# A change to a kernel

A Trainium2 kernel in Tile for eight cores. Each change is traced through the code before it is run; then its result is given, and at the end why.

## The inputs

From the reference program:

~~~python
D_MODEL = 1024
BATCH = 1
SEQ = 1024
DEPTH = 2
MIX_WIDTH = D_MODEL
LRU_WIDTH = MIX_WIDTH // 2
LRU_HEADS = 8
LRU_HEAD_DIM = LRU_WIDTH // LRU_HEADS
LRU_CONV_WIDTH = 4
LRU_C = 8.0
SB_HEADS = 8
SB_HEAD_DIM = (MIX_WIDTH - LRU_WIDTH) // SB_HEADS
SB_WIDTH = SB_HEADS * SB_HEAD_DIM
Q_BLOCK = 128
IN_PROJ_WIDTH = 2 * LRU_WIDTH + 3 * SB_WIDTH
CONF_WIDTH = D_MODEL
CONF_CONV_WIDTH = 31
D_FF = 4 * D_MODEL
RMS_EPS = 1e-6
LN_EPS = 1e-5
N_EVEN = (DEPTH + 1) // 2
N_ODD = DEPTH // 2
kernel_name = "hybrid_rglru_stickbreak_conformer_trunk"
~~~

The reference program's inputs, by name, type and shape, before any split over the cores:

~~~text
x: bfloat16 [1, 1024, 1024]
ev_norm_g: bfloat16 [1, 1024]
ev_w_in: bfloat16 [1, 1024, 2560]
ev_conv_w: bfloat16 [1, 4, 512]
ev_conv_b: bfloat16 [1, 512]
ev_gate_a_w: bfloat16 [1, 8, 64, 64]
ev_gate_a_b: bfloat16 [1, 512]
ev_gate_x_w: bfloat16 [1, 8, 64, 64]
ev_gate_x_b: bfloat16 [1, 512]
ev_lam: bfloat16 [1, 512]
ev_w_out: bfloat16 [1, 1024, 1024]
od_norm_g: bfloat16 [1, 1024]
od_pw1_w: bfloat16 [1, 1024, 2048]
od_pw1_b: bfloat16 [1, 2048]
od_dw_w: bfloat16 [1, 31, 1024]
od_dw_b: bfloat16 [1, 1024]
od_ln_g: bfloat16 [1, 1024]
od_ln_b: bfloat16 [1, 1024]
od_pw2_w: bfloat16 [1, 1024, 1024]
od_pw2_b: bfloat16 [1, 1024]
mlp_norm_g: bfloat16 [2, 1024]
mlp_w1: bfloat16 [2, 1024, 4096]
mlp_w2: bfloat16 [2, 4096, 1024]
final_g: bfloat16 [1024]
~~~

## The kernel

This version passes the check below.

~~~python
from concourse import mybir
import concourse.bass as bass
from concourse.kernels.custom_comms.mesh import tile_mesh_allgather_device, tile_mesh_alltoall_device
A8 = ("core_a", "core_b", "hbm")
RG = [list(range(8))]
AL = mybir.AluOpType
AF = mybir.ActivationFunctionType
AX = mybir.AxisListType
BF = mybir.dt.bfloat16
F32 = mybir.dt.float32
I32 = mybir.dt.int32
NEG = -30000.0
def input_shard_spec():
    return {
        "ev_conv_w": (None, None, A8), "ev_conv_b": (None, A8),
        "ev_gate_a_w": (None, A8, None, None), "ev_gate_x_w": (None, A8, None, None),
        "ev_gate_a_b": (None, A8), "ev_gate_x_b": (None, A8), "ev_lam": (None, A8),
        "od_dw_w": (None, None, A8), "od_dw_b": (None, A8),
        "mlp_w1": (None, None, A8), "mlp_w2": (None, A8, None),
    }
def kernel(tc, ins, outs):
    nc = tc.nc
    out = outs[0]
    V, S, T, G, D = nc.vector, nc.scalar, nc.tensor, nc.gpsimd, nc.sync
    pid = nc.partition_id()
    x = ins["x"][0]
    with tc.sbuf_pool(name="const", bufs=1) as cp, \
            tc.sbuf_pool(name="work", bufs=2) as wp, \
            tc.psum_pool(name="psum", bufs=1) as pp:
        def big(name):
            return pp.tile([128, 512], F32, name=name, tag="big", bufs=5)
        def small(shape, dt, name):
            return pp.tile(shape, dt, name=name, tag="small", bufs=2)
        def ct(shape, dt, name):
            return cp.tile(shape, dt, name=name)
        idb = ct([128, 128], BF, "idb")
        G.memset(idb[:], 0.0)
        G.affine_select(out=idb[:], in_=idb[:], compare_op=AL.not_equal, fill=1.0, base=0, pattern=[[-1, 128]], channel_multiplier=1)
        idf = ct([128, 128], F32, "idf")
        G.memset(idf[:], 0.0)
        G.affine_select(out=idf[:], in_=idf[:], compare_op=AL.not_equal, fill=1.0, base=0, pattern=[[-1, 128]], channel_multiplier=1)
        mhalf = ct([128, 4], F32, "mhalf")
        V.memset(mhalf[:], -0.5)
        ones = ct([128, 128], BF, "ones")
        V.memset(ones[:], 1.0)
        onesf = ct([128, 128], F32, "onesf")
        V.memset(onesf[:], 1.0)
        low = ct([128, 128], BF, "low")
        G.affine_select(out=low[:], in_=ones[:], compare_op=AL.is_gt, fill=0.0, base=0, pattern=[[-1, 128]], channel_multiplier=1)
        mneg = ct([128, 128], BF, "mneg")
        zero = ct([128, 128], BF, "zero")
        V.memset(zero[:], 0.0)
        G.affine_select(out=mneg[:], in_=zero[:], compare_op=AL.is_gt, fill=NEG, base=0, pattern=[[1, 128]], channel_multiplier=-1)
        xt = [wp.tile([128, 4, 1024], BF, name=f"xt{h}", tag="exB", bufs=2) for h in range(2)]
        def load_x(h):
            for j in range(4):
                r0 = 512 * h + 128 * j
                D.dma_start(out=xt[h][:, j, :], in_=x[r0:r0 + 128, :])
        rowg = ct([8, 128], BF, "rowg")
        rows = ct([8, 128], BF, "rows")
        V.memset(rows[:], 0.0)
        rowb = ct([96, 128], BF, "rowb")
        wi = ct([128, 8, 5, 64], BF, "wi")
        w_in = ins["ev_w_in"][0].rearrange("(k p) f -> p k f", p=128)
        D.dma_start(out=rowg[:], in_=ins["ev_norm_g"][0].rearrange("(k p) -> k p", p=128))
        load_x(0)
        for pos, seg in enumerate((1, 0, 2, 3, 4)):
            (S if pos < 2 else G).dma_start(out=wi[:, :, pos, :], in_=w_in[:, :, bass.ds(pid * 64 + 512 * seg, 64)])
        D.dma_start(out=rows[0:4, 0:64], in_=ins["ev_conv_w"][0])
        D.dma_start(out=rows[4:5, 0:64], in_=ins["ev_conv_b"][:, :])
        D.dma_start(out=rows[5:6, 0:64], in_=ins["ev_gate_a_b"][:, :])
        D.dma_start(out=rows[5:6, 64:128], in_=ins["ev_gate_x_b"][:, :])
        D.dma_start(out=rows[6:7, 0:64], in_=ins["ev_lam"][:, :])
        gw = ct([64, 128], BF, "gw")
        D.dma_start(out=gw[:, 0:64], in_=ins["ev_gate_a_w"][0, 0])
        D.dma_start(out=gw[:, 64:128], in_=ins["ev_gate_x_w"][0, 0])
        load_x(1)
        D.dma_start(out=rowb[0:1, :], in_=ins["od_pw1_b"][:, bass.ds(pid * 128, 128)])
        D.dma_start(out=rowb[1:2, :], in_=ins["od_pw1_b"][:, bass.ds(pid * 128 + 1024, 128)])
        D.dma_start(out=rowb[2:3, :], in_=ins["od_dw_b"][:, :])
        D.dma_start(out=rowb[3:34, :], in_=ins["od_dw_w"][0])
        gr = {"ev": 8}
        r0 = 34
        for nm, ap in (("m0", ins["mlp_norm_g"][0]), ("od", ins["od_norm_g"][0]),
                       ("m1", ins["mlp_norm_g"][1]), ("lg", ins["od_ln_g"][0]), ("lb", ins["od_ln_b"][0]),
                       ("pb", ins["od_pw2_b"][0]), ("fg", ins["final_g"])):
            D.dma_start(out=rowb[r0:r0 + 8, :], in_=ap.rearrange("(k p) -> k p", p=128))
            gr[nm] = 32 + r0
            r0 += 8
        wo = cp.tile([128, 8, 1024], BF, name="wo", tag="wo")
        for q in range(4):
            for hf in range(2):
                D.dma_start(out=wo[64 * hf:64 * hf + 64, 2 * q:2 * q + 2], in_=ins["ev_w_out"][0][512 * hf + 128 * q:512 * hf + 128 * q + 128, :].rearrange("(r p) f -> p r f", p=64))
        pw1 = ct([128, 8, 2, 128], BF, "pw1")
        pw2 = ct([128, 8, 1024], BF, "pw2")
        w1 = [ct([128, 8, 512], BF, "w1_0")]
        w2 = [ct([128, 4, 1024], BF, "w2_0")]
        def load_mlp(l):
            s1 = ins["mlp_w1"][l].rearrange("(k p) f -> p k f", p=128)
            s2 = ins["mlp_w2"][l].rearrange("(k p) f -> p k f", p=128)
            for q in range(4):
                D.dma_start(out=w1[l][:, 2 * q:2 * q + 2], in_=s1[:, 2 * q:2 * q + 2])
            for q in range(4):
                D.dma_start(out=w2[l][:, q:q + 1], in_=s2[:, q:q + 1])
        load_mlp(0)
        pw = ins["od_pw1_w"][0].rearrange("(k p) f -> p k f", p=128)
        for s in range(2):
            D.dma_start(out=pw1[:, :, s, :], in_=pw[:, :, bass.ds(pid * 128 + 1024 * s, 128)])
        p2 = ins["od_pw2_w"][0].rearrange("(k p) f -> p k f", p=128)
        for q in range(8):
            D.dma_start(out=pw2[:, q:q + 1], in_=p2[:, q:q + 1])
        vec = ct([128, 128], F32, "vec")
        warm = ct([1, 1], F32, "warm")
        S.activation(out=warm[:], in_=onesf[0:1, 0:1], func=AF.Square)
        gps = small([128, 8], BF, "gps")
        T.transpose(gps[:], rowg[:], idb[0:8, 0:8])
        V.tensor_copy(vec[:, 8:16], gps[:])
        def vec_early():
            vps = small([128, 8], BF, "vps")
            T.transpose(vps[:], rows[:], idb[0:8, 0:8])
            V.tensor_copy(vec[:, 0:8], vps[:])
        def rsqrt(v, shape, name):
            y = wp.tile(shape, F32, name=name + "y")
            t = wp.tile(shape, F32, name=name + "t")
            V.tensor_scalar(out=t[:].bitcast(I32), in0=v.bitcast(I32), scalar1=1, scalar2=None, op0=AL.logical_shift_right)
            V.tensor_scalar(out=y[:].bitcast(I32), in0=t[:].bitcast(I32), scalar1=-1.0, scalar2=1597463007.0, op0=AL.mult, op1=AL.add)
            for _ in range(3):
                V.tensor_tensor(out=t[:], in0=y[:], in1=y[:], op=AL.mult)
                V.scalar_tensor_tensor(out=t[:], in0=t[:], scalar=-0.5, in1=v, op0=AL.mult, op1=AL.mult)
                V.scalar_tensor_tensor(out=y[:], in0=t[:], scalar=1.5, in1=y[:], op0=AL.add, op1=AL.mult)
            return y
        def vec_late():
            vps2 = small([128, 96], BF, "vps2")
            T.transpose(vps2[:, 0:90], rowb[0:90, :], idb[0:90, 0:90])
            V.tensor_copy(vec[:, 32:122], vps2[:, 0:90])
            V.tensor_scalar(out=bg2[:], in0=vc(33), scalar1=0.5, scalar2=None, op0=AL.mult)
        def vc(i, n=1):
            return vec[:, i:i + n]
        wprep = cp.tile([128, 4608], BF, name="wprep", tag="wprep")
        whi = wprep[:, 0:2560].rearrange("p (k s f) -> p k s f", k=8, s=5)
        wlo = wprep[:, 2560:4608].rearrange("p (k s f) -> p k s f", k=8, s=4)
        def w_hi(p0, p1, act, ks=range(8)):
            for k in ks:
                if act:
                    S.activation(out=whi[:, k, p0:p1], in_=wi[:, k, p0:p1], func=AF.Copy, scale=vc(8 + k))
                else:
                    V.tensor_scalar(out=whi[:, k, p0:p1], in0=wi[:, k, p0:p1], scalar1=vc(8 + k), scalar2=None, op0=AL.mult)
        def w_lo(p0, p1, eng):
            for k in range(8):
                eng.scalar_tensor_tensor(out=wlo[:, k, p0:p1], in0=wi[:, k, p0:p1], scalar=vc(8 + k), in1=whi[:, k, p0:p1], op0=AL.mult, op1=AL.subtract)
        c8 = ct([128, 4], F32, "c8")
        bg2 = ct([128, 1], F32, "bg2")
        def prep_c8():
            S.activation(out=c8[:, 0:1], in_=vc(6), func=AF.Softplus, scale=-1.0)
            V.tensor_scalar(out=c8[:, 1:2], in0=c8[:, 0:1], scalar1=4.0, scalar2=None, op0=AL.mult)
            V.tensor_scalar(out=c8[:, 2:3], in0=c8[:, 0:1], scalar1=-4.0, scalar2=None, op0=AL.mult)
            V.tensor_scalar(out=c8[:, 3:4], in0=vc(5), scalar1=0.5, scalar2=None, op0=AL.mult)
        xr = [ct([128, 8, 64], F32, f"xr{h}") for h in range(2)]
        xT = [wp.tile([128, 8, 512], BF, name=f"xT{h}", tag="exA", bufs=2) for h in range(2)]
        qT = [ct([64, 512], BF, f"qT{h}") for h in range(2)]
        kT = [ct([64, 512], BF, f"kT{h}") for h in range(2)]
        vt = [ct([128, 4, 64], BF, f"vt{h}") for h in range(2)]
        xe = [ct([128, 515], F32, f"xe{h}") for h in range(2)]
        V.memset(xe[0][:, 0:3], 0.0)
        hs = [ct([64, 512], F32, f"hs{h}") for h in range(2)]
        Y = [ct([128, 8, 64], BF, f"Y{h}") for h in range(2)]
        sss = {}
        def tr_x(h, j):
            tp = small([128, 8, 128], BF, "tp")
            for k in range(8):
                T.transpose(tp[:, k, :], xt[h][:, j, k * 128:(k + 1) * 128], idb[:])
            V.tensor_copy(xT[h][:, :, j * 128:(j + 1) * 128], tp[:])
        def stats(h):
            ss = sss[h] = wp.tile([128, 4], F32, name="ss")
            for j in range(4):
                junk = wp.tile([128, 1024], BF, name="junk", tag="t2k", bufs=8)
                S.activation(out=junk[:], in_=xt[h][:, j, :], func=AF.Square, accum_out=ss[:, j:j + 1])
        rss, rbs = {}, {}
        def rstd(h):
            ss = sss[h]
            G.tensor_scalar(out=ss[:], in0=ss[:], scalar1=1.0 / 1024, scalar2=1e-6, op0=AL.mult, op1=AL.add)
            rs = rss[h] = wp.tile([128, 4], F32, name="rs")
            G.tensor_tensor(out=rs[:], in0=ss[:], in1=mhalf[:], op=AL.pow)
            dgs4 = []
            for j in range(4):
                dg = wp.tile([128, 128], F32, name="dgr", bufs=4)
                V.tensor_scalar(out=dg[:], in0=idf[:], scalar1=rs[:, j:j + 1], scalar2=None, op0=AL.mult)
                dgs4.append(dg)
            yield
            rp = big("rp")
            for j in range(4):
                T.matmul(rp[:, j * 128:(j + 1) * 128], lhsT=onesf[:], rhs=dgs4[j][:], start=True, stop=True)
            rbs[h] = wp.tile([128, 512], F32, name="rb")
            S.copy(rbs[h][:], rp[:])
        def two(h, name, s0):
            p = big(name)
            for i, w in enumerate((whi, wlo)):
                for k in range(8):
                    T.matmul(p[:], lhsT=w[:, k, s0:s0 + 2, :].rearrange("p a b -> p (a b)"), rhs=xT[h][:, k, :],
                             start=(i == 0 and k == 0), stop=(i == 1 and k == 7))
                yield p
        def proj_pr(h):
            for pr in two(h, "pr", 0):
                yield
            if h == 1:
                V.tensor_copy(xe[1][:, 0:3], xe[0][:, 512:515])
            V.tensor_tensor(out=xe[h][:, 3:515], in0=pr[:], in1=rbs[h][:], op=AL.mult)
        def proj_qkv(h):
            rb = rbs[h]
            for qk in two(h, "qk", 2):
                yield
            V.tensor_tensor(out=qT[h][:], in0=qk[0:64, :], in1=rb[0:64, :], op=AL.mult)
            V.tensor_tensor(out=kT[h][:], in0=qk[64:128, :], in1=rb[64:128, :], op=AL.mult)
            vp = small([128, 4, 64], F32, "vp")
            for j in range(4):
                for k in range(8):
                    T.matmul(vp[:, j, :], lhsT=xT[h][:, k, j * 128:(j + 1) * 128], rhs=whi[:, k, 4, :], start=(k == 0), stop=(k == 7))
            V.tensor_tensor(out=vt[h][:], in0=vp[:], in1=rss[h][:].unsqueeze(2).broadcast_to([128, 4, 64]), op=AL.mult)
            V.tensor_copy(xr[h][:], xT[h][:, :, bass.ds(pid * 64, 64)])
        xcs = {}
        def lru_conv(h):
            xc = xcs[h] = wp.tile([64, 512], F32, name="xcf", tag="t2k", bufs=8)
            V.tensor_scalar(out=xc[:], in0=xe[h][0:64, 0:512], scalar1=vec[0:64, 0:1], scalar2=vec[0:64, 4:5], op0=AL.mult, op1=AL.add)
            for k in range(1, 4):
                V.scalar_tensor_tensor(out=xc[:], in0=xe[h][0:64, k:k + 512], scalar=vec[0:64, k:k + 1], in1=xc[:], op0=AL.mult, op1=AL.add)
        def lru_a(h):
            xc = xcs[h]
            ge = wp.tile([64, 512], F32, name="ge", tag="t2k", bufs=8)
            S.activation(out=ge[:], in_=xe[h][64:128, 3:515], func=AF.Gelu_apprx_tanh)
            xb = wp.tile([64, 512], BF, name="xcb", tag="t1k", bufs=4)
            V.tensor_copy(xb[:], xc[:])
            gt = big("gt")
            T.matmul(gt[:], lhsT=gw[:], rhs=xb[:], start=True, stop=True)
            tr = wp.tile([64, 512], F32, name="tr", tag="t2k", bufs=8)
            S.activation(out=tr[:], in_=gt[0:64, :], func=AF.Tanh, scale=0.5, bias=c8[0:64, 3:4])
            ti = wp.tile([64, 512], F32, name="ti", tag="t2k", bufs=8)
            S.activation(out=ti[:], in_=gt[64:128, :], func=AF.Tanh, scale=0.5, bias=c8[64:128, 3:4])
            th = wp.tile([64, 512], F32, name="th", tag="t2k", bufs=8)
            S.activation(out=th[:], in_=tr[:], func=AF.Tanh, scale=c8[0:64, 1:2], bias=c8[0:64, 1:2])
            V.scalar_tensor_tensor(out=ti[:], in0=ti[:], scalar=1.0, in1=xc[:], op0=AL.add, op1=AL.mult)
            yield
            a = wp.tile([64, 512], F32, name="a", tag="t2k", bufs=8)
            S.activation(out=a[:], in_=tr[:], func=AF.Exp, scale=c8[0:64, 2:3], bias=c8[0:64, 2:3])
            w = wp.tile([64, 512], F32, name="w", tag="t2k", bufs=8)
            V.tensor_tensor(out=w[:], in0=a[:], in1=a[:], op=AL.mult)
            V.scalar_tensor_tensor(out=w[:], in0=w[:], scalar=1.0, in1=th[:], op0=AL.add, op1=AL.mult)
            yield
            S.activation(out=w[:], in_=w[:], func=AF.Sqrt, scale=0.25)
            V.tensor_tensor(out=w[:], in0=w[:], in1=ti[:], op=AL.mult)
            V.tensor_tensor_scan(out=hs[h][:], data0=a[:], data1=w[:], initial=0.0 if h == 0 else hs[0][:, 511:512], op0=AL.mult, op1=AL.add)
            V.tensor_tensor(out=Y[h][0:64].rearrange("p a b -> p (a b)"), in0=ge[:], in1=hs[h][:], op=AL.mult)
        def attn_a(h):
            nb = 4 * h + 4
            st = {}
            run = None
            for b in reversed(range(nb)):
                off = max(0, (b - 4 * h) * 128)
                wd = 512 - off
                z = big("z")
                diag = b >= 4 * h
                T.matmul(z[:, 0:wd], lhsT=kT[b // 4][:, (b % 4) * 128:(b % 4 + 1) * 128], rhs=qT[h][:, off:512], start=True, stop=not diag)
                if diag:
                    T.matmul(z[:, 0:128], lhsT=idb[:], rhs=mneg[:], start=False, stop=True)
                sp = wp.tile([128, 512], BF, name="sp", bufs=8)
                ls = wp.tile([128, 512], BF, name="ls", bufs=8)
                S.activation(out=sp[:, 0:wd], in_=z[:, 0:wd], func=AF.Softplus, scale=0.125)
                S.activation(out=ls[:, 0:wd], in_=z[:, 0:wd], func=AF.Softplus, scale=-0.125)
                st[b] = (off, sp, ls, run)
                sts[h] = st
                if b:
                    if run is None:
                        run = (sp, off)
                    else:
                        rt, ro = run
                        nr = wp.tile([128, 512], BF, name="nr", bufs=7)
                        V.tensor_tensor(out=nr[:, ro - off:wd], in0=sp[:, ro - off:wd], in1=rt[:, 0:512 - ro], op=AL.add)
                        if ro > off:
                            V.tensor_copy(nr[:, 0:ro - off], sp[:, 0:ro - off])
                        run = (nr, off)
                yield
            sts[h] = st
        sts = {}
        def attn_b(h):
            nb = 4 * h + 4
            st = sts[h]
            av = pp.tile([128, 512], F32, name="av", tag="av", bufs=1)
            def tail(b, wt):
                off = st[b][0]
                T.matmul(av[64:128, off:512], lhsT=vt[b // 4][:, b % 4, :], rhs=wt[:, 0:512 - off], start=(b == nb - 1), stop=(b == 0), skip_group_check=True)
            prev = None
            for b in reversed(range(nb)):
                off, sp, ls, run = st[b]
                wd = 512 - off
                ar = big("ar")
                T.matmul(ar[:, 0:wd], lhsT=idb[:], rhs=ls[:, 0:wd], start=True, stop=False)
                T.matmul(ar[:, 0:wd], lhsT=low[:], rhs=sp[:, 0:wd], start=False, stop=run is None)
                if run is not None:
                    rt, ro = run
                    T.matmul(ar[:, ro - off:wd], lhsT=ones[:], rhs=rt[:, 0:512 - ro], start=False, stop=True)
                wt = wp.tile([128, 512], BF, name="wt", tag="t1k", bufs=4)
                S.activation(out=wt[:, 0:wd], in_=ar[:, 0:wd], func=AF.Exp, scale=-1.0)
                if prev is not None:
                    tail(*prev)
                prev = (b, wt)
                yield
            tail(*prev)
            V.tensor_copy(Y[h][64:128].rearrange("p a b -> p (a b)"), av[64:128, :])
            yield
        yT = {}
        def mix_send(h):
            yT[h] = wp.tile([128, 8, 64], BF, name="yT")
            tile_mesh_alltoall_device(tc, yT[h][:], Y[h][:], replica_groups=RG)
        def mix_out(h):
            o = big("o")
            for m in range(8):
                for r in range(8):
                    T.matmul(o[:, m * 64:(m + 1) * 64], lhsT=wo[:, r, m * 128:(m + 1) * 128], rhs=yT[h][:, r, :], start=(r == 0), stop=(r == 7))
                if m == 3:
                    yield
            V.tensor_tensor(out=xr[h][:].rearrange("p a b -> p (a b)"), in0=xr[h][:].rearrange("p a b -> p (a b)"), in1=o[:], op=AL.add)
        def gb(nm):
            return vec[:, gr[nm]:gr[nm] + 8].unsqueeze(2).broadcast_to([128, 8, 64])
        def sumsq_bcast(h, name):
            sq = wp.tile([128, 8, 64], BF, name="sqs", tag="t1k", bufs=4)
            S.activation(out=sq[:], in_=xr[h][:], func=AF.Square)
            p = small([128, 64], F32, name)
            for m in range(8):
                T.matmul(p[:], lhsT=ones[:], rhs=sq[:, m, :], start=(m == 0), stop=(m == 7))
            return p
        def rstd_bcast(sq, eps, name):
            p = small([128, 64], F32, "ssc")
            for m in range(8):
                T.matmul(p[:], lhsT=ones[:], rhs=sq[:, m, :], start=(m == 0), stop=(m == 7))
            v = wp.tile([128, 64], F32, name="rv")
            V.tensor_scalar(out=v[:], in0=p[:], scalar1=1.0 / 1024, scalar2=eps, op0=AL.mult, op1=AL.add)
            return rsqrt(v[:], [128, 64], "rq")
        xas, r2s, rcvs = {}, {}, {}
        def mlp_send(h, l):
            xg = wp.tile([128, 8, 64], BF, name="xg")
            V.tensor_tensor(out=xg[:], in0=xr[h][:], in1=gb("m%d" % l), op=AL.mult)
            xas[h] = wp.tile([128, 8, 8, 64], BF, name="xa", tag="exA", bufs=2)
            tile_mesh_allgather_device(tc, xas[h][:], xg[:], "R p m f -> S p m R f", replica_groups=RG)
            ssp = sumsq_bcast(h, "ssp")
            r2s[h] = wp.tile([128, 64], F32, name="r2")
            V.tensor_scalar(out=r2s[h][:], in0=ssp[:], scalar1=1.0 / 1024, scalar2=1e-6, op0=AL.mult, op1=AL.add)
            V.reciprocal(r2s[h][:], r2s[h][:])
        def mlp_mm(h, l):
            xa = xas[h]
            act = wp.tile([128, 4, 512], BF, name="act")
            dve = (h, l) == (0, 0)
            for mt in range(4):
                p = big("p1")
                for k in range(8):
                    T.matmul(p[:], lhsT=w1[l][:, k, mt * 128:(mt + 1) * 128], rhs=xa[:, k].rearrange("p a b -> p (a b)"), start=(k == 0), stop=(k == 7))
                rl = wp.tile([128, 512], F32, name="rl", tag="t2k", bufs=8)
                if dve:
                    V.tensor_scalar(out=rl[:], in0=p[:], scalar1=0.0, scalar2=None, op0=AL.max)
                else:
                    S.activation(out=rl[:], in_=p[:], func=AF.Relu)
                V.tensor_tensor(out=act[:, mt, :], in0=rl[:], in1=rl[:], op=AL.mult)
                yield
            part = wp.tile([128, 8, 8, 64], BF, name="part", tag="exB", bufs=2)
            for m in range(8):
                p = big("p2")
                for mt in range(4):
                    T.matmul(p[:], lhsT=w2[l][:, mt, m * 128:(m + 1) * 128], rhs=act[:, mt, :], start=(mt == 0), stop=(mt == 3))
                dst = part[:, m].rearrange("p a b -> p (a b)")
                if m % 2 or dve:
                    V.tensor_copy(dst, p[:])
                else:
                    S.copy(dst, p[:])
                yield
            rcvs[h] = wp.tile([128, 8, 8, 64], BF, name="rcv", tag="exC", bufs=2)
            tile_mesh_alltoall_device(tc, rcvs[h][:], part[:], "R p m S f -> S p m R f", replica_groups=RG)
        def mlp_fin(h, l):
            p = big("red")
            for r in range(8):
                T.matmul(p[:], lhsT=idb[:], rhs=rcvs[h][:, :, r, :], start=(r == 0), stop=(r == 7))
            red = wp.tile([128, 8, 64], F32, name="red", tag="t2k", bufs=8)
            V.tensor_tensor(out=red[:], in0=p[:].rearrange("p (a b) -> p a b", a=8), in1=r2s[h][:].unsqueeze(1).broadcast_to([128, 8, 64]), op=AL.mult)
            V.tensor_tensor(out=xr[h][:], in0=xr[h][:], in1=red[:], op=AL.add)
        ue = [ct([128, 542], BF, f"ue{h}") for h in range(2)]
        V.memset(ue[0][:, 0:30], 0.0)
        dgs = {}
        def make_diags():
            dgt = cp.tile([128, 4608], BF, name="dgt", tag="wprep")
            dg31 = dgs[0] = dgt[:, 0:31 * 128].rearrange("p (k f) -> p k f", k=31)
            for k in range(31):
                V.tensor_scalar(out=dg31[:, k], in0=idb[:], scalar1=vc(35 + k), scalar2=0.5, op0=AL.mult, op1=AL.mult)
                if k % 4 == 3:
                    yield
        uns = {}
        def conf_send(h):
            xg = wp.tile([128, 8, 64], F32, name="xgf", tag="t2k", bufs=8)
            V.tensor_tensor(out=xg[:], in0=xr[h][:], in1=gb("od"), op=AL.mult)
            sq = wp.tile([128, 8, 64], BF, name="sqs", tag="t1k", bufs=4)
            S.activation(out=sq[:], in_=xr[h][:], func=AF.Square)
            rp = rstd_bcast(sq, 1e-6, "rp")
            hb = wp.tile([128, 8, 64], BF, name="xg")
            V.tensor_tensor(out=hb[:], in0=xg[:], in1=rp[:].unsqueeze(1).broadcast_to([128, 8, 64]), op=AL.mult)
            xas[h] = wp.tile([128, 8, 8, 64], BF, name="xa", tag="exA", bufs=2)
            tile_mesh_allgather_device(tc, xas[h][:], hb[:], "R p m f -> S p m R f", replica_groups=RG)
        def conf_mm(h):
            xa = xas[h]
            pg, pa = big("pg"), big("pa")
            for s, p in ((1, pg), (0, pa)):
                for k in range(8):
                    T.matmul(p[:], lhsT=pw1[:, k, s, :], rhs=xa[:, k].rearrange("p a b -> p (a b)"), start=(k == 0), stop=(k == 7))
                yield
            tg = wp.tile([128, 512], F32, name="ctg", tag="t2k", bufs=8)
            S.activation(out=tg[:], in_=pg[:], func=AF.Tanh, scale=0.5, bias=bg2[:])
            ua = wp.tile([128, 512], F32, name="cua", tag="t2k", bufs=8)
            S.activation(out=ua[:], in_=pa[:], func=AF.Identity, bias=vc(32))
            if h == 1:
                V.tensor_copy(ue[1][:, 0:30], ue[0][:, 512:542])
            V.scalar_tensor_tensor(out=ue[h][:, 30:542], in0=tg[:], scalar=1.0, in1=ua[:], op0=AL.add, op1=AL.mult)
            p = big("cc")
            for k in range(31):
                T.matmul(p[:], lhsT=dgs[0][:, k, :], rhs=ue[h][:, k:k + 512], start=(k == 0), stop=(k == 30))
                if k % 8 == 7:
                    yield
            uc = wp.tile([128, 8, 64], BF, name="uc")
            S.activation(out=uc[:].rearrange("p a b -> p (a b)"), in_=p[:], func=AF.Identity, bias=vc(34))
            uns[h] = wp.tile([128, 8, 64], BF, name="un")
            tile_mesh_alltoall_device(tc, uns[h][:], uc[:], replica_groups=RG)
        def conf_fin(h):
            un = uns[h]
            mp = small([128, 64], F32, "mp")
            for m in range(8):
                T.matmul(mp[:], lhsT=ones[:], rhs=un[:, m, :], start=(m == 0), stop=(m == 7))
            mean = wp.tile([128, 64], F32, name="mean")
            V.tensor_scalar(out=mean[:], in0=mp[:], scalar1=1.0 / 1024, scalar2=None, op0=AL.mult)
            xc = wp.tile([128, 8, 64], F32, name="xc2", tag="t2k", bufs=8)
            V.tensor_tensor(out=xc[:], in0=un[:], in1=mean[:].unsqueeze(1).broadcast_to([128, 8, 64]), op=AL.subtract)
            sq = wp.tile([128, 8, 64], BF, name="sqs", tag="t1k", bufs=4)
            S.activation(out=sq[:], in_=xc[:], func=AF.Square)
            rp = rstd_bcast(sq, 1e-5, "rp")
            V.tensor_tensor(out=xc[:], in0=xc[:], in1=rp[:].unsqueeze(1).broadcast_to([128, 8, 64]), op=AL.mult)
            y = wp.tile([128, 8, 64], BF, name="y2", tag="t1k", bufs=4)
            for m in range(8):
                S.activation(out=y[:, m, :], in_=xc[:, m, :], func=AF.Silu, scale=vc(gr["lg"] + m), bias=vc(gr["lb"] + m))
            V.tensor_tensor(out=xr[h][:], in0=xr[h][:], in1=gb("pb"), op=AL.add)
            yield
            o = big("o")
            for m in range(8):
                for r in range(8):
                    T.matmul(o[:, m * 64:(m + 1) * 64], lhsT=pw2[:, r, m * 128:(m + 1) * 128], rhs=y[:, r, :], start=(r == 0), stop=(r == 7))
            V.tensor_tensor(out=xr[h][:].rearrange("p a b -> p (a b)"), in0=xr[h][:].rearrange("p a b -> p (a b)"), in1=o[:], op=AL.add)
        def final(h):
            sq = wp.tile([128, 8, 64], BF, name="sqs", tag="t1k", bufs=4)
            S.activation(out=sq[:], in_=xr[h][:], func=AF.Square)
            rp = rstd_bcast(sq, 1e-6, "rp")
            xg = wp.tile([128, 8, 64], F32, name="xgf", tag="t2k", bufs=8)
            V.tensor_tensor(out=xg[:], in0=xr[h][:], in1=gb("fg"), op=AL.mult)
            hb = wp.tile([128, 8, 64], BF, name="xg", tag="t1k", bufs=4)
            V.tensor_tensor(out=hb[:], in0=xg[:], in1=rp[:].unsqueeze(1).broadcast_to([128, 8, 64]), op=AL.mult)
            fo = wp.tile([128, 512], BF, name="fo", tag="t1k", bufs=4)
            fp = small([128, 4, 128], BF, "fp")
            for m in range(8):
                q = 64 * (m // 4)
                T.transpose(fp[q:q + 64, m % 4, :], hb[:, m, :], idb[:])
            V.tensor_copy(fo[:], fp[:].rearrange("p a b -> p (a b)"))
            fa = wp.tile([128, 8, 512], BF, name="fa", tag="exA", bufs=2)
            tile_mesh_allgather_device(tc, fa[:], fo[:], "R p f -> S p R f", replica_groups=RG)
            for q in range(2):
                D.dma_start(out=out[0][512 * h:512 * h + 512, 512 * q:512 * q + 512].rearrange("(r p) f -> p r f", p=64), in_=fa[64 * q:64 * q + 64])
        def run(g, n=100):
            for _ in range(n):
                if next(g, run) is run:
                    return
        def mix2(a, b, na, nb):
            while True:
                for _ in range(na):
                    if next(a, run) is run:
                        return
                run(b, nb)
        E = mybir.EngineType
        with tc.manual_schedule(engines={E.Activation, E.DVE, E.PE}):
            stats(0)
            tr_x(0, 0)
            tr_x(0, 1)
            w_hi(0, 2, False)
            tr_x(0, 2)
            w_hi(2, 4, True)
            tr_x(0, 3)
            rs0 = rstd(0)
            next(rs0)
            w_lo(0, 2, V)
            w_lo(2, 4, V)
            pr = proj_pr(0)
            next(pr)
            run(rs0)
            w_hi(4, 5, True)
            run(pr)
            vec_early()
            qkv = proj_qkv(0)
            next(qkv)
            lru_conv(0)
            run(qkv)
            stats(1)
            prep_c8()
            aa = attn_a(0)
            run(aa, 2)
            tr_x(1, 0)
            run(aa, 1)
            tr_x(1, 1)
            run(aa)
            la0 = lru_a(0)
            next(la0)
            tr_x(1, 2)
            tr_x(1, 3)
            rs1 = rstd(1)
            next(rs1)
            ab = attn_b(0)
            pr = proj_pr(1)
            next(pr)
            next(la0)
            run(ab)
            run(rs1)
            run(pr)
            run(la0)
            mix_send(0)
            qkv = proj_qkv(1)
            run(qkv, 2)
            lru_conv(1)
            run(qkv)
            la1 = lru_a(1)
            next(la1)
            aa = attn_a(1)
            run(aa, 4)
            vec_late()
            run(mix_out(0))
            mlp_send(0, 0)
            run(aa)
            next(la1)
            mm = mlp_mm(0, 0)
            ab = attn_b(1)
            run(ab, 3)
            mix2(ab, mm, 2, 1)
            run(la1)
            mix_send(1)
            dgen = make_diags()
            mix2(dgen, mm, 1, 1)
            run(mix_out(1))
            mlp_send(1, 0)
            run(mm)
            wl1 = cp.tile([128, 8192], BF, name="wl1", tag="wo")
            w1.append(wl1[:, 0:4096].rearrange("p (k f) -> p k f", k=8))
            w2.append(wl1[:, 4096:8192].rearrange("p (k f) -> p k f", k=4))
            load_mlp(1)
            mm = mlp_mm(1, 0)
            run(mm, 4)
            mlp_fin(0, 0)
            conf_send(0)
            run(mm)
            c0 = conf_mm(0)
            run(c0, 2)
            mlp_fin(1, 0)
            conf_send(1)
            run(c0)
            c1 = conf_mm(1)
            run(c1, 2)
            f0 = conf_fin(0)
            run(f0, 1)
            run(c1, 2)
            run(f0)
            mlp_send(0, 1)
            run(c1)
            f1 = conf_fin(1)
            run(f1, 1)
            mm = mlp_mm(0, 1)
            run(mm, 4)
            run(f1)
            mlp_send(1, 1)
            run(mm)
            mm = mlp_mm(1, 1)
            run(mm, 4)
            mlp_fin(0, 1)
            final(0)
            run(mm)
            mlp_fin(1, 1)
            final(1)
~~~

## The check

Each version is built for the chip and then run in the instruction-level simulator with its race detector on. The run must end, and the outputs must be finite and agree with the reference within bounds. A version can fail by a data race, a semaphore race, a deadlock, NaN or inf, wrong values, a read of memory that it has not written, or a refusal by the build. The simulator fills memory that was never written with NaN and refuses most reads of bytes that still belong to an earlier tile. Tile gives a tile its slot at its first write; tiles of one tag take their slots in the order in which the code first writes them, while other ready work may be reordered; a deadlock over slots is found when the kernel is built.

## Change 1, to the kernel above

~~~diff
--- before.py
+++ after.py
@@ -280,30 +280,32 @@
                 yield
             sts[h] = st
         sts = {}
-        def attn_b(h):
+        def attn_b(h, ahead):
             nb = 4 * h + 4
             st = sts[h]
             av = pp.tile([128, 512], F32, name="av", tag="av", bufs=1)
-            def tail(b, wt):
-                off = st[b][0]
-                T.matmul(av[64:128, off:512], lhsT=vt[b // 4][:, b % 4, :], rhs=wt[:, 0:512 - off], start=(b == nb - 1), stop=(b == 0), skip_group_check=True)
-            prev = None
-            for b in reversed(range(nb)):
+            ars = {}
+            def head(b):
                 off, sp, ls, run = st[b]
                 wd = 512 - off
-                ar = big("ar")
+                ar = ars[b] = big("ar")
                 T.matmul(ar[:, 0:wd], lhsT=idb[:], rhs=ls[:, 0:wd], start=True, stop=False)
                 T.matmul(ar[:, 0:wd], lhsT=low[:], rhs=sp[:, 0:wd], start=False, stop=run is None)
                 if run is not None:
                     rt, ro = run
                     T.matmul(ar[:, ro - off:wd], lhsT=ones[:], rhs=rt[:, 0:512 - ro], start=False, stop=True)
+            for b in range(nb - 1, nb - 1 - ahead, -1):
+                head(b)
+            yield
+            for b in reversed(range(nb)):
+                off = st[b][0]
+                wd = 512 - off
                 wt = wp.tile([128, 512], BF, name="wt", tag="t1k", bufs=4)
-                S.activation(out=wt[:, 0:wd], in_=ar[:, 0:wd], func=AF.Exp, scale=-1.0)
-                if prev is not None:
-                    tail(*prev)
-                prev = (b, wt)
-                yield
-            tail(*prev)
+                S.activation(out=wt[:, 0:wd], in_=ars.pop(b)[:, 0:wd], func=AF.Exp, scale=-1.0)
+                if b >= ahead:
+                    head(b - ahead)
+                T.matmul(av[64:128, off:512], lhsT=vt[b // 4][:, b % 4, :], rhs=wt[:, 0:wd], start=(b == nb - 1), stop=(b == 0), skip_group_check=True)
+                yield
             V.tensor_copy(Y[h][64:128].rearrange("p a b -> p (a b)"), av[64:128, :])
             yield
         yT = {}
@@ -505,36 +507,37 @@
             run(aa, 1)
             tr_x(1, 1)
             run(aa)
-            la0 = lru_a(0)
-            next(la0)
             tr_x(1, 2)
             tr_x(1, 3)
             rs1 = rstd(1)
             next(rs1)
-            ab = attn_b(0)
+            la0 = lru_a(0)
+            next(la0)
+            run(rs1)
+            next(la0)
+            ab = attn_b(0, 4)
+            next(ab)
             pr = proj_pr(1)
             next(pr)
-            next(la0)
             run(ab)
-            run(rs1)
             run(pr)
             run(la0)
             mix_send(0)
             qkv = proj_qkv(1)
-            run(qkv, 2)
-            lru_conv(1)
             run(qkv)
-            la1 = lru_a(1)
-            next(la1)
             aa = attn_a(1)
             run(aa, 4)
-            vec_late()
+            lru_conv(1)
             run(mix_out(0))
             mlp_send(0, 0)
             run(aa)
+            vec_late()
+            la1 = lru_a(1)
+            next(la1)
+            ab = attn_b(1, 2)
+            next(ab)
             next(la1)
             mm = mlp_mm(0, 0)
-            ab = attn_b(1)
             run(ab, 3)
             mix2(ab, mm, 2, 1)
             run(la1)
~~~

### Trace

1. Hunks in order.
 - `attn_b(h, ahead)`: the loop is split into `head(b)` (three matmuls into a `big` tile kept in `ars`), a prefix of `ahead` heads with a new yield, then a loop of exp, next head and `av` matmul. It touches tag `big` (bufs=5), `t1k` (bufs=4), bank `av`, and `sp`/`ls`/`nr`.
 - Half 0 schedule: `la0` starts after `rs1`'s first part; `run(rs1)` and the second `next(la0)` come before `attn_b(0, 4)`; `next(ab)` precedes `proj_pr(1)`. It touches `big`, `t2k`, `rb`.
 - Half 1 schedule: `run(qkv)` is no longer split; `lru_conv(1)` moves after four `attn_a(1)` steps; `vec_late()` moves from before `run(mix_out(0))` to after `run(aa)`; `la1` starts later; `attn_b(1, 2)` gets a `next(ab)` before `next(la1)`. It touches `vec`, `bg2`, `t2k`, `big`, `small`.

2. Indices of the new `attn_b`. With nb=4, ahead=4, `range(nb - 1, nb - 1 - ahead, -1)` is 3,2,1,0, and `if b >= ahead` never holds, so each of four heads is issued once. With nb=8, ahead=2, the prefix is 7,6; the loop at b=7 issues head 5, at b=4 head 2, at b=2 head 0, and at b=1,0 none. Each `ars.pop(b)` finds its key. The slice `wt[:, 0:wd]` equals the former `wt[:, 0:512 - off]`. In `av`, start falls on b=nb-1 and stop on b=0, as before. The indices close.

3. Does the 4-deep prefix exhaust `big`? After `next(ab)` four `ar` tiles are live. Then `next(pr)` writes the fifth, `pr`, in its first eight matmuls. The latest `big` tiles before these are `z` of `attn_a(0)`, `rp` (read by `S.copy(rbs[h][:], rp[:])`, inside `run(rs1)`), and `gt` (read by two Tanh activations in the first `next(la0)`). All those readers stand earlier in program order. `run(ab)` then allocates no `big` tile, and its four exps free four slots. The peak is 5 of 5, and no wait points at a later instruction. It closes on `tag="big", bufs=5`.

4. Half 1: two `ar` tiles stay live between steps. `head(b - 2)` is issued after the exp of b, so a third tile may overlap that exp in time. `mlp_mm` adds one `p1`, read by `V.tensor_scalar(out=rl[:], in0=p[:]...` before its yield. The peak is at most 4 of 5. `mix2(ab, mm, 2, 1)` starts after three loop steps; b=4..0 plus the last yield leave six, so it takes three `mm` steps and then meets the end. `z` tiles are consumed in `run(aa)`, earlier. This closes.

5. SBUF tags. `t2k` in half 0: `xcf`, `ge`, `tr`, `ti`, `th`, `a`, `w` make 7 of 8, with no other `t2k` tile written before `run(la0)`. In half 1, `xcf` of `lru_conv(1)` stays live through `mix_out(0)` and `mlp_send(0, 0)`, neither of which writes `t2k`. After the second `next(la1)` the live ones are `ge`, `ti`, `a`, `w`, which leaves room for `rl`. `t1k`: `xcb`, `wt`, `sqs` are each short-lived. `nr` for half 1 is six tiles of 7, and `sp`/`ls` are 8 of 8, with half 0's readers finished before `attn_a(1)` begins. Closed.

6. Inputs of the moved LRU work. `lru_conv(1)` reads `xe[1]`, written in `proj_pr(1)` by `run(pr)`, and `vec[0:64, 0:5]`, written by `vec_early()` through `V.tensor_copy(vec[:, 0:8], vps[:])`. `lru_a(1)` reads `c8` from `prep_c8()` and `hs[0]` from `run(la0)`. `proj_pr(1)` reads `rbs[1]`, now made sooner. All are present.

7. The moved `vec_late()`. It is the only writer of the late columns: `V.tensor_copy(vec[:, 32:122], vps2[:, 0:90])`. Which reads of `vec` at or above column 32 now precede it? The new order is `run(mix_out(0))`, `mlp_send(0, 0)`, `run(aa)`, `vec_late()`.
 `mix_out(0)` reads `wo`, `yT`, `xr` and no `vec`, so it is unaffected.
 `mlp_send(0, 0)` begins with `V.tensor_tensor(out=xg[:], in0=xr[h][:], in1=gb("m%d" % l), op=AL.mult)`. `gb("m0")` is `vec[:, gr["m0"]:gr["m0"] + 8]`. In the loader r0 starts at 34 and `gr[nm] = 32 + r0`, so `gr["m0"]` is 66 and the operand is `vec[:, 66:74]`.

8. Who wrote `vec[:, 66:74]` before that read? The stores so far are `vec[:, 8:16]` from `gps` and `vec[:, 0:8]` from `vec_early()`. Nothing else writes `vec`; it has its own name in the bufs=1 pool, without a memset. The DMAs of `mlp_norm_g` fill `rowb`, not `vec`. So columns 66 to 73 are unwritten.

9. Could the scheduler move the copy ahead of the read? Both are VectorE instructions inside `tc.manual_schedule(engines={E.Activation, E.DVE, E.PE})`, which fixes DVE in code order. Besides, the read is traced first, so the later copy is a write after a read and is ordered behind it. The Trainium skill's PSUM and SBUF pages offer no implicit zero. The read therefore meets never-written bytes on every schedule.

10. What follows: the fill is NaN, so all of `xg` becomes NaN on all cores and the allgather spreads it through `xa`. The `ssp` path reads `xr` only and stays finite. The later uses are in order: `make_diags` reads `vc(35 + k)`, and `conf_mm` reads `bg2` and `vc(32)`, after `vec_late()`. Only `gb("m0")` for half 0 is early; `mlp_send(1, 0)` comes later and is sound.

11. Weighing. The attention rework and the bank budget close, at exactly five slots in half 0. The one certain fault is the read of `vec[:, 66:74]` in `mlp_send(0, 0)` ahead of its only writer. The primary event is a read of never-written SBUF; NaN in `xg` is its consequence, so a report phrased as NaN is the nearest alternative. The forecast is failure by an unwritten read.

Verdict before the run: it reads memory that it has not written, or goes out of bounds (chance of passing: 2 in 100).

### Result

The version read memory that it had not written, or went out of bounds.

~~~text
concourse.bass_interp.WorkerFailure: Worker process crashed during simulation: 1 (exit code 1), 2 (exit code 1), 3 (exit code 1), 4 (exit code 1), 5 (exit code 1), 6 (exit code 1), 7 (exit code 1), 8 (exit code 1)
Worker 1 raised RuntimeError: Attempt to read data for sbuf tensor vec_205 (id: 26) accessed memory that's uninitialized
(The other workers' errors are in this exception's `raised`, and on stderr.)
~~~

## Trying a fix

Steps 7 and 8 found this fault: the message's `vec_205` is the tile `vec`, read uninitialized through `gb("m0")`, columns 66 to 73, in `mlp_send(0, 0)`. The repair must place `vec_late()` before that call; directly before it keeps the deferral behind `lru_conv(1)` and `mix_out(0)`.

~~~diff
--- before.py
+++ after.py
@@ -530,7 +530,7 @@
             lru_conv(1)
             run(mix_out(0))
+            vec_late()
             mlp_send(0, 0)
             run(aa)
-            vec_late()
             la1 = lru_a(1)
             next(la1)
~~~

The copy into `vec[:, 32:122]` now precedes every read of those columns, `gb("m0")` included, and `bg2` is still ready for `conf_mm`. `vps2` takes one of two `small` slots, whose earlier tile `vp` was read long before, and `ssp` takes the other. The counts of five `big`, eight `t2k` and four `t1k` slots appear to hold, so passing is likely. Chance of passing: 90 in 100.

The patched version passed the check.

The run confirms that the early read is gone and that the rest of change 1 passes with it; the patched version was not run on a chip. The patch cures the fault. It gives up only the deferral of `vec_late()` past `mlp_send(0, 0)` and `run(aa)`; the attention and `lru_conv(1)` hunks stay, though no run tested either alone. The slot between `lru_conv(1)` and `run(mix_out(0))` would also put the copy before the read. The try names `vp` as the earlier tile in the slot of `vps2`, which the code does not settle: the last two `small` tiles before it are `tp` of `tr_x(1, 3)` and `vp` of `proj_qkv(1)`. Both were read before, so its conclusion stands.

## Why change 1 failed

The deciding rule is the check's: a read by a VectorE instruction of SBUF that the kernel has not written is refused. Before the change, `vec_late()` stood ahead of `run(mix_out(0))` and so ahead of `mlp_send(0, 0)`; that code order alone protected the gains. A chip would be harmed too, by the code: half 0 of the first MLP would be scaled by whatever SBUF held there, not by `mlp_norm_g` (not run).

The trace in hindsight. The forecast was right. Step 7 found the early read, step 8 recounted the writers, and step 9 ruled out a reordering.

Step 4 holds when recounted: after three loop steps the generator has b=4 to b=0 and the last yield left, six in all, and `mix2` runs `mm` after each pair, so three `mm` steps is right.

Step 5 is false in "with no other `t2k` tile written before `run(la0)`": `stats(0)` and `stats(1)` write four `junk` tiles of that tag each, those of `stats(1)` between `xcf` and `ge`. Nothing reads a `junk` tile, so its slot is free once it is written, and the step's conclusion stands.

Step 9's sentence on implicit zeros is too wide: the Trainium skill's PSUM page states that PSUM reads 0.0 everywhere in the first kernel of a fresh process. `vec` lies in SBUF, so the step's conclusion stands.

Step 10's "all of `xg` becomes NaN" and its spread were not reached: the simulator refused the read first. The patched version, which keeps the attention hunk, passed, and that settles the doubts of steps 3 to 5 on slots.

To carry over. When a schedule change moves a call that fills a shared constant tile, compute the columns it writes and check every call it was moved past for reads of them, including reads hidden in helpers such as `gb`.
